# A change to a kernel

A Trainium2 kernel in raw Bass. Each change is traced through the code before it is run; then its result is given, and at the end why.

## The inputs

From the reference program:

~~~python
D_MODEL = 1024
BATCH = 1
SEQ = 256
DEPTH = 1
RET_WIDTH = D_MODEL
RET_HEADS = 8
RET_HEAD_DIM = RET_WIDTH // RET_HEADS
RET_CHUNK = 128
ROPE_BASE = 10000.0
LRU_WIDTH = D_MODEL
LRU_BLOCKS = 8
LRU_BLOCK_DIM = LRU_WIDTH // LRU_BLOCKS
LRU_C = 8.0
CONV_WIDTH = 4
MIX_WIDTH = RET_WIDTH + LRU_WIDTH
IN_SPLITS = (RET_WIDTH, 2 * RET_WIDTH, 3 * RET_WIDTH, 4 * RET_WIDTH, 4 * RET_WIDTH + LRU_WIDTH)
IN_WIDTH = 4 * RET_WIDTH + 2 * LRU_WIDTH
NORM_EPS = 1e-6
DEPTH_2 = 2
CTX_LEN = 256
GRID_W = 64
N_BRANCH = 3
BRANCH_W = D_MODEL // 2
HEAD_DIM = 64
ML_HEADS = 4
ML_HEAD_DIM = BRANCH_W // ML_HEADS
ML_CHUNK = 64
GQA_HEADS = BRANCH_W // HEAD_DIM
GQA_KV_HEADS = 2
GQA_GROUP = GQA_HEADS // GQA_KV_HEADS
NA_HEADS = BRANCH_W // HEAD_DIM
NA_WIN_R = 8
NA_WIN_C = 16
Q_BLOCK = 128
ROPE_THETA = 10000.0
FFN_DIM = ((8 * D_MODEL // 3 + 127) // 128) * 128
CONV_K = 3
EPS = 1e-6
IN_SPLITS_2 = tuple(sum(IN_SIZES[:i + 1]) for i in range(len(IN_SIZES) - 1))
def setup_inputs(seed=0):
    out = dict(first_inputs(seed))
    for name, value in second_inputs(seed + 1).items():
        if name != "x":
            out[name + "_2"] = value
    return out
def setup_inputs(seed=0):
    import zlib
    import numpy as np
    out = dict(_drawn_inputs(seed))
    spreads = {}
    factors = {'conv_b': 2.829,
     'gate_a_b': 34.225,
     'gate_x_b': 23.445,
     'g_post_ffn_2': 2.762,
     'g_ml_out_2': 3.097,
     'g_q_2': 8.0,
     'g_k_2': 8.0,
     'na_rpb_2': 25.557,
     'conv_b_2': 5.458}
    for name, (base, spread) in spreads.items():
        noise = np.random.default_rng([zlib.crc32(name.encode()), seed]).standard_normal(out[name].shape)
        drawn = base * np.exp(spread * noise) if base else spread * noise
        out[name] = jnp.asarray(drawn.astype(out[name].dtype))
    for name, factor in factors.items():
        out[name] = (out[name] * factor).astype(out[name].dtype)
    return out
~~~

## The kernel

This version passes the check below. Parts that the changes do not touch are left out, as marked.

~~~python
from contextlib import ExitStack
import numpy as np
import concourse.bass as bass
from concourse import mybir
F32 = mybir.dt.float32
F32R = mybir.dt.float32r
ACT = mybir.ActivationFunctionType
ALU = mybir.AluOpType
AX = mybir.AxisListType
P = 128
D = 1024
KD = D // P
# ... lines 13 to 15 left out
COLS = 512
KP = 2
RING = 4
RET_EVERY, RET_SKIP, GA_EVERY, ML_EVERY, GA_SKIP, GATE_EVERY = 4, 2, 1, 1, 6, 2
# ... lines 20 to 33 left out
LAYERS = 2
# ... lines 35 to 111 left out
def build(nc, wst, mods_in, c_in, x_in, ctx_in, vec_in, tab_in, rot_in, decay_in, gatew_in, rowg_in, gout_in, bias_in, out, plan,
# ... lines 113 to 146 left out
    S = R
# ... lines 148 to 199 left out
    rs = small("rs", [P, 64])
    att = small("att", [P, 4, 4])
    eps = small("eps", [P, 1])
# ... lines 203 to 239 left out
    def normed_pair(x, l, which, gi, p):
        of = groups(l, which)[gi]
# ... lines 242 to 294 left out
    bank = [es.enter_context(nc.psum_tensor(f"bank{b}", [P, 512], F32)) for b in range(8)]
# ... lines 296 to 321 left out
        def next(self, key):
            self.n += 1
            plan[(self.name, key)] = (self.name, self.n)
            return self.sem, 1
# ... lines 326 to 374 left out
    post_ms = Counter("post_ms")
# ... lines 376 to 402 left out
    stat_ready = Counter("stat_ready")
# ... lines 404 to 420 left out
    def take(pe, key, pool="rot"):
# ... lines 422 to 433 left out
    def psum(key):
        return bank[plan.get(("bank", key), (0, 1))[0]]
    def filled_at(key):
        kind, b, n, _ = plan.get(("filled", key), ("bank", 0, 1, 0))
        return bank_filled[b] if kind == "bank" else piece_used, n
# ... lines 439 to 442 left out
        last = l == LAYERS - 1
# ... lines 444 to 454 left out
    class Steps:
# ... lines 456 to 458 left out
        def next(self):
            return self.tell(self.chain, self.chain.n)
        def tell(self, counter, key):
            inc = counter.next(key)
            self.at = counter.name, counter.n
            return inc
        def drain(self, key):
            b, n = plan.get(("bank", key), (0, 1))
            self.at = f"bank_drained{b}", n
            return bank_drained[b], 1
        def last(self):
            return by_name[self.at[0]], self.at[1]
        def mark(self, counter, key):
            plan[(counter.name, key)] = self.at
    A, W = Steps("act_chain"), Steps("dve_chain")
    with nc.Block() as block:
        @block.sync
        def _(sp):
# ... lines 477 to 485 left out
            def load_gain(l, which):
# ... lines 487 to 491 left out
                for c in range(2 if l == 0 else 1):
                    row = gain_rows[gain_index(l, which), c, :, :].rearrange("k p -> (k p)").unsqueeze(0)
                    sp.dma_start(dst[:, 1 - c, :], row.to_broadcast([P, D])).then_inc(gain_loaded, 16)
            store_at, load_at = {}, {}
            for l in range(LAYERS):
# ... lines 497 to 499 left out
                load_at[piece("w_down", l, 0) + 5] = l, "ffn"
            after = mod_after()
            m = 0
            for p in range(NPIECES):
# ... lines 504 to 521 left out
                while m < len(after) and after[m] <= p:
                    slot, _, earlier = mod_place(m)
                    if earlier is not None:
                        sp.wait_ge(mod_used, earlier + 1)
                    sp.dma_start(mod_slot[slot], mods_in[m]).then_inc(mod_loaded[slot], 16)
                    m += 1
# ... lines 528 to 534 stand in the diff
                at = pieces[0]
                order = [([p], banks) for p in range(n - RING if by_bank else n)]
                if by_bank:
                    order += [(range(n - RING, n), [bank_]) for bank_ in banks]
                for some, of in order:
                    for p in some:
                        s = (at + p) % RING
                        pieces[0] = at + p + 1
                        if of[0][0] == banks[0][0]:
# ... lines 544 to 547 left out
                        for key, subs in of:
                            if key not in held:
                                held[key] = take(pe, key, pool) if opens else psum(key)
                            for i, (oc, wc, xcols) in enumerate(subs):
                                for kk in range(KP):
                                    k = p * KP + kk
                                    for t, (w, x) in enumerate(((w_hi, x_hi), (w_hi, x_lo), (w_lo, x_hi))):
                                        wa, xa = w[:, s, kk, wc], tokens(x, first_k + k, xcols)
                                        st, mv_ = (wa, xa) if weights_stationary else (xa, wa)
                                        mm = pe.matmul(held[key][:, oc], st, mv_,
                                                       start=(opens and k == 0 and t == 0 and i == 0),
                                                       stop=(closes and k == tiles - 1 and t == 2), skip_group_check=True)
                            if key == banks[-1][0]:
                                mm.then_inc(piece_used, 1)
                                if p == n - 1 and closes:
                                    plan[("filled", key)] = ("piece", 0, at + n, at + n)
                            elif p == n - 1 and closes:
                                mm.then_inc(*filled(key))
                                b, count = plan[("filled", key)][1:3]
# ... lines 567 to 573 stand in the diff
                per = 512 // nt
                return [((key, g), [(slice(j * nt, (j + 1) * nt), slice((g * per + j) * P, (g * per + j + 1) * P), xs)
                                    for j in range(per)]) for g in range(n // per)]
            def gemm_T(key, xs, x_hi, x_lo, n=4, tiles=KD, **more):
                gemm(blocks_T(key, n, None, xs), tiles, x_hi, x_lo, True, **more)
            def gemm_tok(key, tts, x_hi, x_lo, tiles=KD, cols=COLS, at=0, **more):
                per = 512 // cols
                banks = []
                for g in range(len(tts) // per):
                    banks.append(((key, g), [(slice(j * cols, (j + 1) * cols), slice(at, at + cols),
                                              slice(tts[g * per + j] * P, (tts[g * per + j] + 1) * P)) for j in range(per)]))
                gemm(banks, tiles, x_hi, x_lo, False, **more)
# ... lines 586 to 609 left out
            def ret_scores(h):
# ... lines 611 to 615 left out
                mm.then_inc(*filled(("rs", h)))
            def ret_out(h):
                pe.wait_ge(*drained_at(("rs", h)))
# ... lines 619 to 630 left out
            def norm_T(l, which, gi, pool="rot"):
                of = groups(l, which)[gi]
                if not by_rows(l, which):
                    for t in of:
                        pe.wait_ge(*diag_ready.at((l, which, t)))
                for p in range(KD // 2):
                    if p % 2 == 0 and by_rows(l, which):
                        for t in of:
                            pe.wait_ge(*(right_ready if p else left_ready).at((l, which, t)))
                    ps = take(pe, ("nT", l, which, gi, p), pool)
                    for j in range(2):
                        k = 2 * p + j
                        for n, t in enumerate(of):
                            o = (j * len(of) + n) * P
                            if by_rows(l, which):
                                mm = pe.transpose(ps[:, o:o + P], rows_of(l, which, t)[:, k * P:(k + 1) * P], ident)
                            else:
                                mm = pe.matmul(ps[:, o:o + P], resid[t // 2][:, t % 2, k * P:(k + 1) * P], diag[:, t, :],
                                               start=True, stop=True)
                    mm.then_inc(*filled(("nT", l, which, gi, p)))
                if gi and which == "ffn" and l != LAYERS - 1:
                    turn["rot"] -= KD // 2
            def gemm_by_groups(banks, l, which):
# ... lines 654 to 657 left out
                for gi, of in enumerate(groups(l, which)):
                    a, b = of[0] * P, (of[-1] + 1) * P
                    for p in range(n):
# ... lines 661 to 667 left out
                        for key, pool_, subs, stationary in banks:
# ... lines 669 to 671 left out
                            for oc, wc, xc in mine:
                                x0, x1 = max(a, xc.start), min(b, xc.stop)
                                o = slice(oc.start + x0 - xc.start, oc.start + x1 - xc.start) if stationary else oc
                                for kk in range(KP):
                                    k = p * KP + kk
                                    for t, (w, x) in enumerate(((w_hi, hT_hi), (w_hi, hT_lo), (w_lo, hT_hi))):
                                        opens = key not in held
# ... lines 679 to 751 left out
            early = Beside(retention_early(), RET_EVERY, 0)
# ... lines 753 to 777 left out
            for l in range(LAYERS):
# ... lines 779 to 850 left out
                gemm_by_groups(first, l, "mix")
# ... lines 852 to 941 left out
                na = Beside(attention("na", nv, nprob), NA_EVERY[l], NA_SKIP[l])
                merge(0, na)
                merge(1, na)
                na.finish()
# ... lines 946 to 955 stand in the diff
                    for g in range(2):
                        ps = take(pe, (("up", l, 0), g))
                        for j in range(2):
                            for n, t in enumerate(q_tts):
# ... lines 960 to 963 left out
                if last:
                    gemm_by_groups([((("upt", l), t), "acc", [(slice(0, COLS), slice(0, COLS), slice(t * P, (t + 1) * P))], False)
                                    for t in q_tts], l, "ffn")
                    turned = Beside(turn_up())
                else:
                    up = blocks_T(("up", l, 0), 4, None, qs)
                    gemm_by_groups([(key, "acc" if g < 2 else "rot", subs, True) for g, (key, subs) in enumerate(up)], l, "ffn")
# ... lines 971 to 973 left out
                for c in range(2):
                    gemm_tok(("down", l, c), q_tts, fT_hi, fT_lo, tiles=FB, by_bank=c == 1,
# ... lines 976 to 978 left out
        def _(act):
            a = nc.scalar
            def split_hi(upto):
                while hi_done[0] < min(upto, NPIECES):
                    p = hi_done[0]
                    act.wait_ge(raw_loaded[p % RING], 16 * (p // RING + 1))
                    if p >= RING:
                        act.wait_ge(piece_used, p - RING + 1)
                    used = slice(0, USED_COLS[p])
                    a.activation(w_hi[:, p % RING, :, used], w_raw[:, p % RING, :].rearrange("p (k n) -> p k n", k=KP)[:, :, used],
                                 ACT.Copy).then_inc(hi_ready, 1)
                    hi_done[0] += 1
# ... lines 991 to 994 left out
            a.activation(rs[:, 60:61], eps[:], ACT.Sqrt).then_inc(*A.next())
# ... lines 996 to 999 left out
            a.activation(rs[:, 0:2], ss[:, 0:2], ACT.Sqrt, scale=1.0 / D, bias=eps[:]).then_inc(*A.tell(root_ready, "b1"))
            act.wait_ge(vec_loaded, 16)
            for g in range(KD // 2):
                split_hi(g + 1)
                act.wait_ge(*filled_at(("xT", g)))
# ... lines 1005 to 1017 left out
            def lru_in(c):
                for g in range(2):
                    key = (("in", c), g)
                    ahead(key)
                    act.wait_ge(*filled_at(key))
# ... lines 1023 to 1026 left out
            def lru_gate(n):
                key = ("gate", n)
                ahead(key)
                act.wait_ge(*filled_at(key))
                a.activation(lru_r[:, n, :], psum(key)[:, 0:T], ACT.Sigmoid, bias=V("gate_a_b", n)).then_inc(*A.next())
                a.activation(lru_i[:, n, :], psum(key)[:, T:2 * T], ACT.Sigmoid, bias=V("gate_x_b", n)).then_inc(*A.drain(key))
            def swap(c, dst, i):
                for g in range(2):
                    key = (("in", c), g)
                    ahead(key)
                    act.wait_ge(*filled_at(key))
# ... lines 1038 to 1041 left out
            def silu_T(c):
                for g in range(2):
                    key = (("in", c), g)
                    ahead(key)
                    act.wait_ge(*filled_at(key))
                    b = 4 * (c - 6) + 2 * g
                    a.activation(glT[:, b:b + 2, :], psum(key)[:].rearrange("p (b t) -> p b t", b=2), ACT.Silu)\
                        .then_inc(*A.drain(key))
            def tok(c, dst, func):
                half = slice(0, COLS) if c < 6 else slice(COLS, D)
                for g in range(2):
                    key = (("in", c), g)
                    ahead(key)
                    act.wait_ge(*filled_at(key))
                    a.activation(dst[:, g, half], psum(key)[:], func).then_inc(*A.drain(key))
            def ret_sqrt(h):
                ahead(("ro", h))
                act.wait_ge(*ret_var.at(h))
                a.activation(bnst[:, h % 2, 6:8], bnst[:, 2 + h % 2, 0:2], ACT.Sqrt).then_inc(*A.tell(ret_root, h))
            def ret_mix(h):
                ahead(("ry", h))
                act.wait_ge(*filled_at(("ry", h)))
# ... lines 1064 to 1088 left out
            a.activation(xc[:], xc[:], ACT.Sqrt, bias=1.0).then_inc(*A.tell(lru_mult, 0))
# ... lines 1090 to 1117 left out
            act.wait_ge(*drained_at(("rs", HEADS - 1)))
# ... lines 1119 to 1139 left out
            def norm_hi(l, which, gi, p):
                act.wait_ge(*hT_tmp_ready.at((l, which, gi, p)))
                if shared(l, which):
                    o = 0 if which == "mix" else 3
                    key, of = ("nT", l, which, gi, p), groups(l, which)[gi]
                    s = 1 - of[0] // 2
                    a.activation(ntmp_pair(l, which, gi, p)[:, 0, :], psum(key)[:, 0:len(of) * P], ACT.Identity,
                                 scale=scol[:, 2 * p, s:s + 1], bias=modT[:, l, 8 * o + 2 * p, s:s + 1]).then_inc(*A.drain(key))
                    act.wait_ge(*A.last())
                a.activation(normed_pair(hT_hi, l, which, gi, p), ntmp_pair(l, which, gi, p), ACT.Copy)\
                    .then_inc(*A.tell(hT_hi_ready, (l, which, gi, p)))
            for t in range(NT):
                norm_left(0, "mix", t)
            split_hi(LAST_OUT + 2)
            for p in range(KD // 2):
                norm_hi(0, "mix", 0, p)
                if p in (1, 2):
                    split_hi(LAST_OUT + 2 + p)
            for t in range(NT):
                ahead((("out", 1), t))
                if t:
                    split_hi(LAST_OUT + 8)
# ... lines 1162 to 1164 left out
                a.activation(rs[:, t:t + 1], ss[:, t:t + 1], ACT.Sqrt, scale=1.0 / D, bias=eps[:])\
                    .then_inc(*A.tell(root_ready, ("b1out", t)))
                split_hi(LAST_OUT + 5)
                norm_root(0, "mix", 2 + t, sg[:, t, :])
                split_hi(LAST_OUT + 6)
                norm_left(0, "mix", 2 + t)
# ... lines 1171 to 1176 stand in the diff
                        final = c == 1 and nxt is not None and g == len(tts) - 1
                        o, junk = o_of(which, t), junk_of(which, t)
# ... lines 1179 to 1190 stand in the diff
                                act.wait_ge(*merged_ready.at((l, KD - 1)))
                            a.activation(o[:, 0:COLS], psum(key)[:], ACT.Copy).then_inc(*A.next())
                        act.wait_ge(*A.last())
# ... lines 1194 to 1205 stand in the diff
                                    norm_left(*nxt, tts[-2])
                            if nxt is not None:
                                if g == len(tts) - 2:
                                    split_hi(after + 1)
                                    if two:
                                        split_hi(after + 2)
                                        norm_hi(*nxt, 0, 0)
                                norm_root(*nxt, t, o)
                                if two and g < len(tts) - 2:
                                    norm_left(*nxt, t)
                            if final:
# ... lines 1217 to 1223 stand in the diff
                            if nxt is None:
                                act.wait_ge(*resid_ready.at(("end", t)))
                                act.dma_start(out[:, t - NT, :], resid[1][:, t - NT, :]).then_inc(out_stored, 16)
            for l in range(LAYERS):
                last = l == LAYERS - 1
# ... lines 1229 to 1233 left out
                def slots(keys, evacuate, tiles=KD, beside=None):
                    for p in range(tiles // KP):
                        for g, key in enumerate(keys):
                            if p == tiles // KP - 1:
                                ahead(key)
                                act.wait_ge(*filled_at(key))
# ... lines 1240 to 1242 left out
                def evac_T(key, dst, func=ACT.Copy, scale=1.0, nt=None, beside=None, halves=False):
                    nt = nt or nq
                    per = 512 // nt
                    def evacuate(g, key):
                        a.activation(dst[:, g * per:(g + 1) * per, TT - nt:TT],
                                     psum(key)[:].rearrange("p (b t) -> p b t", b=per), func, scale=scale)\
                            .then_inc(*(A.tell(qk_hi, key) if halves else A.drain(key)))
                    slots([(key, g) for g in range(4 // per)], evacuate, beside=beside)
                def evac_tok(key, ts, out_of, func=ACT.Copy, scale=1.0, beside=None):
                    def evacuate(g, key):
                        dst, src = out_of(ts[g], psum(key))
                        a.activation(dst, src, func, scale=scale).then_inc(*A.drain(key))
                    slots([(key, g) for g in range(len(ts))], evacuate, beside=beside)
                def attention(kind, y, prob):
                    def exponential(h, t):
# ... lines 1258 to 1261 left out
                        if h >= 4:
                            act.wait_ge(*filled_at((kind, "t", l, h - 4, t)))
                        elif t > q_tts[0]:
                            act.wait_ge(*filled_at((kind, "t", l, h - 4 + AH, t - 1)))
                        act.wait_ge(*neg_max.at((kind, l, h, t)))
                        a.activation(prob[:, prob_of(h, t), 0:keys(t)], psum((kind, "s", l, h, t))[:, 0:keys(t)], ACT.Exp,
                                     bias=att[:, h % 4, 0:1], accum_out=ss[:, 32 + t % 2 * AH + h:33 + t % 2 * AH + h])\
                            .then_inc(*A.drain((kind, "s", l, h, t)))
                        A.mark(exp_done, (kind, l, h, t))
                    def turned(h, t):
                        if h >= 4:
                            act.wait_ge(*probT_used.at((kind, l, h // 2 * 2 - 4, t)))
                        elif t > q_tts[0]:
                            act.wait_ge(*(filled_at((kind, "o", l, t - 1)) if h >= 2 else probT_used.at((kind, l, AH - 4, t - 1))))
                        ahead((kind, "t", l, h, t))
                        act.wait_ge(*filled_at((kind, "t", l, h, t)))
                        a.activation(turned_of(kind, h)[:, 0:keys(t)], psum((kind, "t", l, h, t))[:, 0:keys(t)], ACT.Copy)\
                            .then_inc(*A.drain((kind, "t", l, h, t)))
                    def result(t):
                        key = (kind, "o", l, t)
                        ahead(key)
                        act.wait_ge(*filled_at(key))
                        a.activation(y[:, :, t * P:(t + 1) * P], psum(key)[:].rearrange("p (j t) -> p j t", j=4), ACT.Copy)\
                            .then_inc(*A.drain(key))
# ... lines 1286 to 1304 left out
                for t in tts:
                    key = (("kv", l), t)
                    ahead(key)
                    act.wait_ge(*filled_at(key))
# ... lines 1309 to 1311 left out
                    for d in range(2):
                        at = 2 * P + 2 * MH * d
                        a.activation(acol[:, t, :, 32 * d:32 * d + MH],
                                     ps[:, at:at + 2 * MH].rearrange("p (j h) -> p j h", j=2), ACT.Copy)\
                            .then_inc(*(A.drain(key) if d else A.next()))
                A.mark(gates_ready, l)
                for g, t in enumerate(q_tts):
                    key = (("aq", l), g)
                    ahead(key)
                    act.wait_ge(*filled_at(key))
                    a.activation(aq[:, t, :], psum(key)[:], ACT.Copy).then_inc(*A.drain(key))
                for j, name in enumerate(("i_bias", "f_bias")):
                    key = ("gates", l, j)
                    ahead(key)
                    act.wait_ge(*filled_at(key))
                    a.activation(rows[0:G, j, :], psum(key)[0:G, :], ACT.Identity, bias=V(f"{name}{l}")[0:G])\
                        .then_inc(*A.drain(key))
# ... lines 1329 to 1337 left out
                a.activation(rs[:, 8:48], ss[:, 8:48], ACT.Sqrt).then_inc(*A.tell(qk_root, l))
                evac_T(("mq", l), mqT)
                def heads_hi():
                    for j in range(4):
                        key = ("gqT", l, j)
                        ahead(key)
                        act.wait_ge(*filled_at(key))
                        a.activation(gqT_hi[:, j, t0:TT], psum(key)[:, t0:TT], ACT.Copy).then_inc(*A.tell(qk_hi, key))
                        yield
                    for j in range(2):
                        key = ("gkT", l, j)
                        ahead(key)
                        act.wait_ge(*filled_at(key))
# ... lines 1351 to 1388 left out
                a.activation(rs[:, 8:24], ss[:, 8:24], ACT.Sqrt, scale=4.0).then_inc(*A.tell(ml_root, l))
                def mlstm_T():
                    for h in range(MH):
                        key = ("my", l, h)
                        ahead(key)
                        act.wait_ge(*filled_at(key))
# ... lines 1395 to 1398 left out
                def merge(b, beside=None):
                    per = 512 // nq
                    def gates(half):
                        def gate(g, key):
                            if b == 0:
                                if half == 0 and g == 0:
                                    act.wait_ge(*filled_at(("mh", l, MH - 1, 1, len(q_tts) // 2 - 1)))
# ... lines 1406 to 1414 left out
                            a.activation(dst, psum(key)[:].rearrange("p (b t) -> p b t", b=per), ACT.Tanh, scale=0.5)\
                                .then_inc(*A.drain(key))
# ... lines 1417 to 1421 left out
                    for half in range(2):
# ... lines 1423 to 1429 left out
                        if half == 1 and b < 2:
# ... lines 1431 to 1433 left out
                            act.wait_ge(*filled_at((("br", l, b, 1), 4 // per - 1)))
# ... lines 1435 to 1452 left out
                if last:
                    for t in q_tts:
                        key = (("upt", l), t)
                        ahead(key)
                        act.wait_ge(*filled_at(key))
                        a.activation(up_tok[:, t - NT, :], psum(key)[:], ACT.Copy).then_inc(*A.drain(key))
                for c in range(FB // 2 + lag):
                    if c < FB // 2:
                        for g in range(4 // per):
                            key = (("up", l, c), g)
                            ahead(key)
                            act.wait_ge(*filled_at(key))
# ... lines 1465 to 1486 left out
        def _(dve):
            v = nc.vector
            lo_done = [0]
            def split_lo(upto):
                while lo_done[0] < min(upto, NPIECES):
                    p = lo_done[0]
                    dve.wait_ge(hi_ready, p + 1)
                    used = slice(0, USED_COLS[p])
                    v.tensor_tensor(w_lo[:, p % RING, :, used], w_raw[:, p % RING, :].rearrange("p (k n) -> p k n", k=KP)[:, :, used],
                                    w_hi[:, p % RING, :, used].bitcast(F32), ALU.subtract).then_inc(lo_ready, 1)
                    lo_done[0] += 1
# ... lines 1498 to 1501 left out
            v.memset(eps[:], EPS).then_inc(*W.tell(eps_ready, 0))
# ... lines 1503 to 1506 left out
            v.reciprocal(rs[:, 2:4], rs[:, 0:2]).then_inc(*W.next())
# ... lines 1508 to 1513 left out
            for g in range(KD // 2):
# ... lines 1515 to 1517 left out
                for j in range(2):
                    k = 2 * g + j
                    v.scalar_tensor_tensor(xT_lo[:, k, :], ps[:, j * T:(j + 1) * T], V("norm_in_g", k),
                                           xT_hi[:, k, :].bitcast(F32), ALU.mult, ALU.subtract)\
                        .then_inc(*(W.drain(("xT", g)) if j else W.next()))
# ... lines 1523 to 1531 left out
            after = mod_after()
# ... lines 1533 to 1556 left out
            def rotate(key, dst, b, rotated, tk):
# ... lines 1558 to 1561 left out
                v.tensor_tensor(rot_tmp[:], ps, rot[:, 0, :].unsqueeze(1).to_broadcast([P, 2, T]), ALU.mult).then_inc(*W.drain(key))
# ... lines 1563 to 1567 left out
            def conv_pair(i):
# ... lines 1569 to 1571 left out
                for j in range(3):
# ... lines 1573 to 1575 left out
                    for n in (2 * i, 2 * i + 1):
                        ps = psum(key)[:, n % 2 * T:n % 2 * T + T - late]
                        v.scalar_tensor_tensor(xc[:, n, late:T], ps, V("conv_w", 8 * j + n), xc[:, n, late:T], ALU.mult, ALU.add)\
                            .then_inc(*(W.drain(key) if j == 2 and n % 2 else W.next()))
                for n in (2 * i, 2 * i + 1):
                    W.mark(conv_ready, n)
            def ret_decay(h):
                key = ("rs", h)
                ahead(key)
                dve.wait_ge(*filled_at(key))
                ps = psum(key)
                if h >= 2:
                    ahead(("ro", h - 2))
                    dve.wait_ge(*filled_at(("ro", h - 2)))
                v.tensor_tensor(sT[:, h % 2, 0:T], ps[:, 0:T], decay[:, h, :], ALU.mult).then_inc(*W.next())
                v.tensor_tensor(sT[:, h % 2, T:T + P], ps[:, T:T + P], decay[:, h, 0:P], ALU.mult).then_inc(*W.drain(key))
            def ret_stats(h):
                key = ("ro", h)
                ahead(key)
                dve.wait_ge(*filled_at(key))
# ... lines 1596 to 1609 left out
            def ret_normed(h):
# ... lines 1611 to 1616 left out
                if h >= 2:
                    ahead(("ry", h - 2))
                    dve.wait_ge(*filled_at(("ry", h - 2)))
                for t in range(NT):
                    v.tensor_scalar(onrm[:, h % 2, t * P:(t + 1) * P], ps[:, t * P:(t + 1) * P], mu[:, t:t + 1],
                                    bnst[:, 2 + h % 2, 2 + t:3 + t], ALU.subtract, ALU.mult)\
                        .then_inc(*(W.drain(key) if t == NT - 1 else W.next()))
# ... lines 1624 to 1627 left out
            def ret_lo(h):
                ahead(("ry", h))
                dve.wait_ge(*ret_hi.at(h))
                v.tensor_tensor(mix_lo[:, h, :], psum(("ry", h))[:, 0:T], mix_hi[:, h, :].bitcast(F32), ALU.subtract)\
                    .then_inc(*W.drain(("ry", h)))
# ... lines 1633 to 1787 left out
            def norm_tmp(l, which, gi, p):
                o = 0 if which == "mix" else 3
                key = ("nT", l, which, gi, p)
                of = groups(l, which)[gi]
                dve.wait_ge(*filled_at(key))
                s = 1 - of[0] // 2
                tmp = ntmp_pair(l, which, gi, p)
                for j in range(2):
                    k = 2 * p + j
                    if shared(l, which):
                        if j:
                            v.tensor_scalar(tmp[:, j, :], psum(key)[:, j * len(of) * P:(j + 1) * len(of) * P], scol[:, k, s:s + 1],
                                            modT[:, l, 8 * o + k, s:s + 1], ALU.mult, ALU.add)\
                                .then_inc(*W.tell(hT_tmp_ready, (l, which, gi, p)))
                    else:
                        v.tensor_scalar(tmp[:, j, :], psum(key)[:, j * len(of) * P:(j + 1) * len(of) * P], scol[:, k, s:s + 1],
                                        modT[:, l, 8 * o + k, s:s + 1], ALU.mult, ALU.add)\
                            .then_inc(*(W.drain(key) if j else W.next()))
                if not shared(l, which):
                    W.mark(hT_tmp_ready, (l, which, gi, p))
            def norm_lo(l, which, gi, p):
                dve.wait_ge(*hT_hi_ready.at((l, which, gi, p)))
                v.tensor_tensor(normed_pair(hT_lo, l, which, gi, p), ntmp_pair(l, which, gi, p),
                                normed_pair(hT_hi, l, which, gi, p).bitcast(F32), ALU.subtract)\
                    .then_inc(*W.tell(hT_ready, (l, which, gi, p)))
# ... lines 1813 to 1823 left out
            for p in range(KD // 2):
                norm_tmp(0, "mix", 0, p)
                if p < 2:
                    split_lo(LAST_OUT + 1 + p)
                norm_lo(0, "mix", 0, p)
                if p >= 2:
                    split_lo(LAST_OUT + 1 + p)
            for t in range(NT):
                for c in range(2):
# ... lines 1833 to 1836 left out
                    dve.wait_ge(*filled_at(key))
                    r = resid[1][:, t, c * COLS:(c + 1) * COLS]
                    v.tensor_tensor(r, psum(key)[:], r, ALU.add).then_inc(*W.drain(key))
                W.mark(h1_ready, t)
# ... lines 1841 to 1843 left out
                v.reciprocal(rs[:, 2 + t:3 + t], rs[:, t:t + 1]).then_inc(*W.next())
                dve.wait_ge(*W.last())
                v.scalar_tensor_tensor(resid[1][:, t, :], resid[1][:, t, :], rs[:, 2 + t:3 + t], gout_row[:],
                                       ALU.mult, ALU.mult).then_inc(*W.tell(resid_ready, (0, "mix", 2 + t)))
                split_lo(LAST_OUT + 5)
# ... lines 1849 to 1854 stand in the diff
                    if which == "ffn":
                        v.memset(acol[:], 0.0).then_inc(*W.tell(gates_clear, l + 1))
                    norm_gains(*nxt)
                    post_gains(*nxt)
                for g, t in enumerate(tts):
# ... lines 1860 to 1862 left out
                    v.tensor_tensor(o[:, 0:COLS], o[:, 0:COLS], gains[:, t // 2, 0:COLS], ALU.mult).then_inc(*W.next())
                for g, t in enumerate(tts):
                    key = ((w, l, 1), g)
                    o = o_of(which, t)
                    final = nxt is not None and g == len(tts) - 1
# ... lines 1868 to 1890 stand in the diff
                    dve.wait_ge(*W.last())
                    dve.wait_ge(*post_root.at((l, which, t)))
                    v.reciprocal(ss[:, 28 + t:29 + t], rs[:, 4 + t:5 + t]).then_inc(*W.next())
                    dve.wait_ge(*W.last())
                    r = resid[t // 2][:, t % 2, :]
                    if l == 0 and which == "mix" and t < 2:
                        dve.wait_ge(ctx_loaded, 32)
                    v.scalar_tensor_tensor(r, o, ss[:, 28 + t:29 + t], r, ALU.mult, ALU.add)\
# ... lines 1899 to 1904 stand in the diff
                        norm_tmp(*nxt, 0, 2)
                    if nxt is not None:
                        if g == len(tts) - 2:
                            if two:
                                norm_tmp(*nxt, 0, 0)
                            split_lo(after + 1)
                            if two:
                                norm_lo(*nxt, 0, 0)
                                norm_tmp(*nxt, 0, 1)
# ... lines 1914 to 1920 stand in the diff
                            norm_tmp(*nxt, 0, 3)
                        norm_lo(*nxt, 0, 3)
                        norm_second(*nxt)
            for l in range(LAYERS):
                last = l == LAYERS - 1
# ... lines 1926 to 1953 left out
                v.reciprocal(ss[:, 8:48], rs[:, 8:48]).then_inc(*W.next())
# ... lines 1955 to 2000 left out
                def attention(kind, prob):
# ... lines 2002 to 2005 left out
                    def maxes(h, t):
# ... lines 2007 to 2009 left out
                        dve.wait_ge(*filled_at(key))
# ... lines 2011 to 2019 left out
                    def scale(h, t):
                        dve.wait_ge(*exp_done.at((kind, l, h + 1, t)))
                        c = 32 + t % 2 * AH + h
                        v.reciprocal(rs[:, c:c + 2], ss[:, c:c + 2]).then_inc(*W.next())
                        dve.wait_ge(*W.last())
                        for i in range(2):
                            p_ = prob[:, prob_of(h + i, t), 0:keys(t)]
                            v.tensor_scalar(p_, p_, rs[:, c + i:c + i + 1], None, ALU.mult)                                .then_inc(*W.tell(scaled, (kind, l, h + i, t)))
# ... lines 2028 to 2045 left out
                def halves(key, lo, hi, scale=1.0):
                    dve.wait_ge(*qk_hi.at(key))
                    for j, (dst, src, cols) in enumerate(zip(lo, hi, range(0, 512, 512 // len(lo)))):
# ... lines 2049 to 2051 left out
                        ins.then_inc(*(W.drain(key) if j == len(lo) - 1 else W.next()))
                for j in range(4):
# ... lines 2054 to 2056 left out
                    v.tensor_tensor(gqT_lo[:, j, t0:TT], psum(key)[:, t0:TT], gqT_hi[:, j, t0:TT].bitcast(F32), ALU.subtract)\
                        .then_inc(*W.drain(key))
# ... lines 2059 to 2123 left out
                dve.wait_ge(*filled_at(key))
                v.tensor_copy(acol[:].rearrange("p t j g -> p (t j g)"), psum(key)[:, 0:8 * G]).then_inc(*W.drain(key))
                W.mark(acol_ready, l)
                v.memset(mv[:, :, :, P:P + 1], 1.0).then_inc(*W.next())
                def ml_exponents(h, d, s):
# ... lines 2129 to 2131 left out
                    dve.wait_ge(*filled_at(key))
                    if h:
                        ahead(("mh", l, h - 1, d, len(q_tts) // 2 - 1))
                        dve.wait_ge(*filled_at(("mh", l, h - 1, d, len(q_tts) // 2 - 1)))
# ... lines 2136 to 2143 left out
                    for n, (u0, u1, masked) in enumerate(ops):
# ... lines 2145 to 2148 left out
                        ins.then_inc(*(W.drain(key) if fin and s == 3 else W.next()))
                    W.mark(ml_e, (l, h, d, s))
                def ml_weights(h):
                    for s in range(4):
                        key = ("ms", l, h, s)
                        ahead(key)
                        dve.wait_ge(*filled_at(key))
                        parts = [(d, u0, u1) for d in range(2) for u0, u1 in ml_ranges(d, s, t0 // P)]
                        for n, (d, u0, u1) in enumerate(parts):
                            dve.wait_ge(*ml_exp.at((l, h, d, s)))
                            w_ = ml_w[:, d, s, u0:u1]
                            v.tensor_tensor(w_, psum(key)[:, u0:u1], w_, ALU.mult)\
                                .then_inc(*(W.drain(key) if n == len(parts) - 1 else W.next()))
                    W.mark(ml_w_ready, (l, h))
                def ml_norm(h, d):
                    for g in range(len(q_tts) // 2):
                        key = ("mh", l, h, d, g)
                        ahead(key)
                        dve.wait_ge(*filled_at(key))
# ... lines 2168 to 2170 left out
                        v.tensor_copy(rs[:, 48:50], ps[:, :, P]).then_inc(*W.next())
# ... lines 2172 to 2178 left out
                        v.reciprocal(rs[:, 50:52], rs[:, 52:54]).then_inc(*W.next())
                        dve.wait_ge(*W.last())
                        for j in range(2):
                            dst = ptmp[:, ta + j, h * P:(h + 1) * P]
                            if d == 0:
                                v.tensor_scalar(dst, ps[:, j, 0:P], rs[:, 50 + j:51 + j], None, ALU.mult)\
                                    .then_inc(*(W.drain(key) if j == 1 else W.next()))
                            else:
                                v.scalar_tensor_tensor(dst, ps[:, j, 0:P], rs[:, 50 + j:51 + j], dst, ALU.mult, ALU.add)\
                                    .then_inc(*(W.drain(key) if j == 1 else W.next()))
# ... lines 2189 to 2224 left out
                v.reciprocal(ss[:, 8:24], rs[:, 8:24]).then_inc(*W.next())
# ... lines 2226 to 2233 left out
                def mlstm_lo():
                    if l == 0:
                        dve.wait_ge(*W.last())
                    for h in range(MH):
# ... lines 2238 to 2240 left out
                        v.scalar_tensor_tensor(yT_lo[:, h, t0:TT], psum(key)[:, t0:TT], V(f"g_ml{l}", h),
                                               yT_hi[:, h, t0:TT].bitcast(F32), ALU.mult, ALU.subtract).then_inc(*W.drain(key))
# ... lines 2243 to 2251 left out
                def merge(b, beside=None):
                    per = 512 // nq
                    banks = 4 // per
# ... lines 2255 to 2295 left out
                def branch(b, half, g, per):
                    key = (("br", l, b, half), g)
                    ahead(key)
                    dve.wait_ge(*filled_at(key))
# ... lines 2300 to 2304 left out
                    if b == 0:
                        v.scalar_tensor_tensor(m, m, 1.0, ps, ALU.add, ALU.mult).then_inc(*W.drain(key))
# ... lines 2307 to 2490 left out
~~~

## The check

Each version is built for the chip and then run in the instruction-level simulator with its race detector on. The run must end, and the outputs must be finite and agree with the reference within bounds. A version can fail by a data race, a semaphore race, a deadlock, NaN or inf, wrong values, a read of memory that it has not written, or a refusal by the build. The simulator fills memory that was never written with NaN and refuses most reads of bytes that still belong to an earlier tile. The race detector takes semaphore waits and drains, with what follows from them, as order. Queue order serves between TensorE's matmuls and transposes, except in the row-tile case below; on another engine it does not order a compute instruction's write after an earlier compute instruction's read, whatever the distance. It also counts as data races, when nothing orders them, two engines on one PSUM bank and 32-partition quadrant, reads included; two matmuls from different row tiles of one tiling mode into one bank and quadrant; and two Pool instructions in which different Q7 cores both read or both write the same 16 partitions, the cores being counted from each operand's start partition. A wait on an engine's compute instruction covers its earlier compute instructions. Most reads of SBUF or PSUM bytes last written under another tensor's name are refused, padding included.

## Change 1, to the kernel above

~~~diff
--- before.py
+++ after.py
@@ -528,7 +528,7 @@
         @block.tensor
         def _(pe):
             def gemm(banks, tiles, x_hi, x_lo, weights_stationary, beside=None, inputs=None,
-                     by_bank=False, first_k=0, opens=True, closes=True, pool=None, within=None):
+                     by_bank=False, first_k=0, opens=True, closes=True, pool=None, within=None, before=2):
                 pool = pool or ("gemm" if beside else "rot")
                 held = {}
                 n = tiles // KP
@@ -567,7 +567,7 @@
                                 plan[("filled", key)] = ("bank", b, count, at + n - RING + 1 if by_bank else at + n)
                             if beside:
                                 beside.slot()
-                        if within and len(of) == 1 and of[0][0] == banks[-1][0] and p == n - 3:
+                        if within and len(of) == 1 and of[0][0] == banks[-1][0] and p == n - 1 - before:
                             within()
             def blocks_T(key, n, x, xs):
                 nt = xs.stop - xs.start
@@ -946,10 +946,8 @@
                 merge(2)
                 for c in range(2):
                     gemm_tok(("wo", l, c), q_tts, mg_hi, mg_lo, by_bank=c == 1,
-                             within=None if last or c == 0 else lambda: norm_T(0, "ffn", 0),
+                             within=None if c == 0 else lambda l=l: norm_T(l, "ffn", 0), before=1 if last else 2,
                              inputs=None if c else lambda p, l=l: merged_ready.at((l, KP * p + KP - 1)))
-                if last:
-                    norm_T(l, "ffn", 0)
                 def turn_up():
                     for t in q_tts:
                         pe.wait_ge(*drained_at((("upt", l), t)))
@@ -1171,6 +1169,7 @@
             for p in range(KD // 2):
                 norm_hi(0, "mix", 1, p)
             def output(l, which, w, tts, nxt):
+                last = l == LAYERS - 1
                 for c in range(2):
                     for g, t in enumerate(tts):
                         key = ((w, l, c), g)
@@ -1179,12 +1178,19 @@
                         two = nxt is not None and shared(*nxt)
                         if nxt is not None:
                             after = piece("w_up", l, 0) if which == "mix" else piece("w_in_2", l + 1, 0)
+                        early = final and last and which == "mix"
                         if final:
                             split_hi(after + 2)
                             if two:
                                 norm_hi(*nxt, 0, 1)
+                            if early:
+                                split_hi(after + 3)
+                                for p in range(2):
+                                    norm_hi(*nxt, 0, p)
                         else:
                             ahead(key)
+                        if c == 1 and g == 0:
+                            a.activation(rs[:, 60:61], eps[:], ACT.Sqrt).then_inc(*A.next())
                         act.wait_ge(*filled_at(key))
                         if c == 0:
                             if which == "mix" and g == 0:
@@ -1194,12 +1200,14 @@
                         a.activation(junk, psum(key)[:], ACT.Square, accum_out=ss[:, 8 + 2 * t + c:9 + 2 * t + c])\
                             .then_inc(*(A.tell(stat_ready, (l, which, t)) if c else A.drain(key)))
                         if c:
-                            if final and not two:
+                            if final and not two and not early:
                                 norm_hi(*nxt, 0, 0)
                             act.wait_ge(*post_ms.at((l, which, t)))
                             a.activation(rs[:, 4 + t:5 + t], ss[:, 24 + t:25 + t], ACT.Sqrt, scale=1.0 / D, bias=eps[:])\
                                 .then_inc(*A.tell(post_root, (l, which, t)))
-                            if final:
+                            if early:
+                                norm_hi(*nxt, 0, 2)
+                            elif final:
                                 split_hi(after + 3)
                                 norm_hi(*nxt, 0, 2 if two else 1)
                                 if two:
@@ -1217,7 +1225,7 @@
                                 if two:
                                     norm_left(*nxt, t)
                                 split_hi(after + 4)
-                                if not two:
+                                if not two and not early:
                                     norm_hi(*nxt, 0, 2)
                                 for gi, p in ((0, 3), (1, 0), (1, 1), (1, 2), (1, 3)):
                                     norm_hi(*nxt, gi, p)
@@ -1849,6 +1857,7 @@
                 norm_right(0, "mix", 2 + t)
             norm_second(0, "mix")
             def post(l, which, w, tts, gains, nxt):
+                last = l == LAYERS - 1
                 split_lo(piece("w_out_2" if which == "mix" else "w_down", l, 1) + RING - 1)
                 dve.wait_ge(gain_loaded, 16 * gain_loads(l, which))
                 if nxt is not None:
@@ -1868,23 +1877,35 @@
                     two = nxt is not None and shared(*nxt)
                     if nxt is not None:
                         after = piece("w_up", l, 0) if which == "mix" else piece("w_in_2", l + 1, 0)
+                    early = final and last and which == "mix"
+                    if early:
+                        norm_tmp(*nxt, 0, 0)
                     if final:
                         split_lo(after + 2)
                         if two:
                             norm_lo(*nxt, 0, 1)
                             norm_tmp(*nxt, 0, 2)
+                        elif not early:
+                            norm_tmp(*nxt, 0, 0)
                         else:
-                            norm_tmp(*nxt, 0, 0)
+                            norm_lo(*nxt, 0, 0)
+                            norm_tmp(*nxt, 0, 1)
+                            norm_lo(*nxt, 0, 1)
                     else:
                         ahead(key)
+                    dve.wait_ge(*filled_at(key))
+                    v.tensor_tensor(o[:, COLS:D], psum(key)[:], gains[:, t // 2, COLS:D], ALU.mult).then_inc(*W.next())
                     dve.wait_ge(*stat_ready.at((l, which, t)))
                     v.tensor_tensor(ss[:, 24 + t:25 + t], ss[:, 8 + 2 * t:9 + 2 * t], ss[:, 9 + 2 * t:10 + 2 * t], ALU.add)\
-                        .then_inc(*W.tell(post_ms, (l, which, t)))
-                    v.tensor_tensor(o[:, COLS:D], psum(key)[:], gains[:, t // 2, COLS:D], ALU.mult).then_inc(*W.drain(key))
+                        .then_inc(*W.drain(key))
+                    W.mark(post_ms, (l, which, t))
                     if final and two:
                         norm_right(*nxt, tts[-2])
                         split_lo(after + 3)
                         norm_lo(*nxt, 0, 2)
+                    elif early:
+                        split_lo(after + 3)
+                        norm_tmp(*nxt, 0, 2)
                     elif final:
                         norm_lo(*nxt, 0, 0)
                         norm_tmp(*nxt, 0, 1)
@@ -1899,6 +1920,8 @@
                         .then_inc(*W.tell(resid_ready, (*(nxt or ("end",)), t)))
                     if final and two:
                         norm_tmp(*nxt, 0, 3)
+                    elif early:
+                        norm_lo(*nxt, 0, 2)
                     elif final:
                         norm_lo(*nxt, 0, 1)
                         split_lo(after + 3)
@@ -1914,7 +1937,7 @@
                         if not (two and g == len(tts) - 2):
                             norm_right(*nxt, t)
                     if final:
-                        if not two:
+                        if not two and not early:
                             norm_lo(*nxt, 0, 2)
                         split_lo(after + 4)
                         if not two:
~~~

### Trace

1. Inventory of the diff, in order.
   - `gemm` gains `before=2`, and `within()` fires at `p == n - 1 - before` in place of `p == n - 3`.
   - The "wo" call now passes `within` for both layers at c=1, with `before=1` in the last. The separate `norm_T(l, "ffn", 0)` after the loop goes.
   - ACT `output`: adds `last` and `early`; early `norm_hi` calls for p=0,1 before the final Square; a new Sqrt from `eps` into `rs[:, 60:61]` at c=1, g=0; `norm_hi` p=2 moved after the `post_root` Sqrt.
   - DVE `post`: adds `early`; `norm_tmp`/`norm_lo` moved; the product `o[:, COLS:D] = psum(key) * gains` moved before the `stat_ready` wait, behind a new `filled_at(key)` wait. The drain increment moves to the `ss` addition, and `post_ms` becomes a mark on it.

2. The `within` arithmetic. For "wo", tiles=KD=8 and KP=2, so n=4. With by_bank, `range(n - RING)` is empty and each bank runs p=0..3 with `len(of) == 1`. For l=0, `before=2` fires at p=1, which is the old n-3=1. For l=1, `before=1` fires at p=2, after the third piece of the last bank. `lambda l=l` binds the layer, and `norm_T(0, ...)` is unchanged for l=0. So layer 0 on the TensorE side is as before.

3. Can the last layer stall? At p=2 of the final bank, `norm_T(1, "ffn", 0)` waits on the ready event of each tile in `groups(1, "ffn")[0]`, then takes four banks. If that group held tile 3, whose output half is still being accumulated, the wait could never be met. `groups` is left out. The consumers in `output` run `norm_hi(*nxt, 0, p)` before the final key's `filled_at`, which fits a group of earlier tiles only. The question stays open on unseen lines. It concerns layer 1 alone, after layer 0's output has run.

4. Split counters in the early path. ACT does `split_hi(after + 2)`, then `split_hi(after + 3)`, before `filled_at` of the final bank. `split_hi` waits `piece_used >= p - RING + 1`. With `after = piece("w_up", 1, 0)`, the highest piece split is after+2, needing piece after-2 used, plus one in count: `piece_used >= after - 1`. If w_up follows w_out_2 directly, after-1 is the final "wo" piece and after-2 its third piece. The third piece's increment `mm.then_inc(piece_used, 1)` precedes `within()`, so TensorE gives it without ACT's help. That wait is satisfiable, provided the piece order is as named; the plan lines are left out.

5. The early DVE order is `norm_tmp(0,0)`, `split_lo`, `norm_lo(0,0)`, `norm_tmp(0,1)`, `norm_lo(0,1)`. ACT's is `norm_hi(0,0)`, `norm_hi(0,1)`. Each `norm_hi` waits `hT_tmp_ready` and each `norm_lo` waits `hT_hi_ready`. For p=0, tmp precedes hi, which precedes lo, and p=1 is alike. `split_lo(after + 2)` between them needs `hi_ready` from ACT's `split_hi(after + 2)`, issued ahead of the `norm_hi` calls. No cycle forms there. After the final product, `norm_tmp(0,2)` comes before DVE waits `post_root`, and ACT issues the `post_root` Sqrt before `norm_hi(0,2)`. `norm_lo(0,2)` stands after that. This chain closes too, if `shared` is false for that stage; its body is not printed.

6. The new Sqrt reads `eps` [P,1] in SBUF and writes one column of `rs`. `eps` is written by the DVE memset at `eps_ready`, and an earlier Sqrt already used the same operands. Its earlier write to that column sits many waited `A.last()` points back. `A.next()` moves `A.at`, and the following `act.wait_ge(*A.last())` merely waits for this instruction. Operands are legal.

7. The moved product, at layer 0, which="mix", c=1, g=0, t=tts[0]. ACT's lines are `act.wait_ge(*filled_at(key))`, `act.wait_ge(*A.last())`, then `a.activation(junk, psum(key)[:], ACT.Square, accum_out=...)`, which tells `stat_ready`. DVE's key is `((w, l, 1), g)`, the same one. Its lines are now `dve.wait_ge(*filled_at(key))`, then `v.tensor_tensor(o[:, COLS:D], psum(key)[:], gains...)`, then `dve.wait_ge(*stat_ready.at((l, which, t)))`. Both read all 512 columns on 128 partitions of one bank.

8. Does anything order these two reads? For DVE after ACT, the only event would be `stat_ready`, and it now stands behind the product. For ACT after DVE, the event would be `post_ms` or the bank drain. ACT waits `post_ms` only after its Square, and the drain comes on the later `ss` addition. Between `filled_at` and the Square in the c=1 arm, the printed lines hold only the wait on ACT's own chain. `A.last()` names an ACT increment, so it says nothing about DVE. Both engines start from the same TensorE completion. The old text had DVE wait `stat_ready` first, and that closed the pair.

9. Are reads against reads harmless? No. The PSUM page of the Trainium skill states that a ScalarE read with a VectorE read on one bank and quadrant raises the collision error, reads included, and the check counts it likewise. All four quadrants are shared here. The pair recurs for each t of each `output`/`post` call, in final and plain trips alike, since the moved lines are outside every `if`.

10. Drain bookkeeping after the move. The addition's wait on `stat_ready` covers the Square, and its drain increment follows the product on DVE. An increment on the later instruction covers the earlier one by the check's rule, so the bank's release to TensorE is sound. `W.mark(post_ms, ...)` points to that drain count, which ACT can wait for. `ss` columns 8+2t and 9+2t are still read after `stat_ready`. These parts hold; they do not order the two readers.

11. Weighing. The unordered pair on the PSUM bank is certain by the wait graph and is met first in layer 0's "wo" output, tile 0, half 1. The open question on the last layer's `norm_T` lies later and rests on unseen `groups`. Values would likely remain right in the simulator, so the race detector is expected to report the ACT Square against the DVE product on that bank.

Verdict before the run: it fails with a data race (chance of passing: 3 in 100).

### Result

The version failed with a data race.

~~~text
PsumBankConflict: PSUM bank conflict (core 0): Activation READ(bank4) and the earlier DVE READ(bank4) both use PSUM bank 4, partitions 0-31, and nothing orders them: the earlier instruction is DVE instruction #1054 and engine Activation is only synchronized with DVE instructions through #1050.
Prior Instruction I-16968 : DVE TensorTensor wait:S[bank_filled4]>=62 out=[dt.float32@o_mix_77_set+512:[[4096, 128], [1, 512]]] in=[dt.float32@bank4_set:[[512, 128], [1, 512]], dt.float32@gain_mix_128_set+512:[[2048, 128], [1, 512]]] op=AluOpType.mult  update:S[dve_chain]++1
Current Instruction I-13343 : ACT Activation wait:S[act_chain]>=53 out=[dt.float32@junk_mix_130_set:[[2048, 128], [1, 512]], dt.float32@ss_122_set+9:[[64, 128], [1, 1]]] in=[dt.float32@bank4_set:[[512, 128], [1, 512]], 0, 1, 0] func=ActivationFunctionType.Square  update:S[stat_ready]++1
~~~

## Trying a fix

Steps 7 to 9 found this fault. The earlier instruction, DVE #1054, is the product that waits `bank_filled4`>=62; the current one is the ACT Square that waits only `act_chain`>=53 and raises `stat_ready`. Both read bank 4, and ACT is synchronized with DVE only through #1050. The repair puts the `stat_ready` wait before the product.

~~~diff
--- before.py
+++ after.py
@@ -1895,6 +1895,6 @@
                         ahead(key)
                     dve.wait_ge(*filled_at(key))
+                    dve.wait_ge(*stat_ready.at((l, which, t)))
                     v.tensor_tensor(o[:, COLS:D], psum(key)[:], gains[:, t // 2, COLS:D], ALU.mult).then_inc(*W.next())
-                    dve.wait_ge(*stat_ready.at((l, which, t)))
                     v.tensor_tensor(ss[:, 24 + t:25 + t], ss[:, 8 + 2 * t:9 + 2 * t], ss[:, 9 + 2 * t:10 + 2 * t], ALU.add)\
                         .then_inc(*W.drain(key))
~~~

`stat_ready` is raised by the Square itself, so the product now follows that read in every trip. No increment changes: the addition still releases the bank after both reads and stands for `post_ms`. ACT waits for nothing from this trip's DVE product before its Square, so no cycle is added. The remaining risk is a fault that the early stop hid, most likely in the last layer's early `norm_T` and `split_hi`, where `groups`, `take` and the buffer choices are left out. Chance of passing: 82 in 100.

The patched version passed the check.

The pass confirms that the `stat_ready` wait ahead of the product orders the two reads, and the check found no further fault behind the race. The patched version was not run on a chip. The patch cures the fault and gives up the overlap of product and Square; the product stays ahead of the `ss` addition.

## Why change 1 failed

The deciding rule is that two engines on one PSUM bank and 32-partition quadrant need an order between them, reads included. It stands in the message, the check and the Trainium skill's PSUM page. Before the change, the product came behind DVE's `stat_ready` wait. On a chip, reads that overlap would raise `PSUM_COLLISION` and mostly return wrong data; this kernel was not run on one.

The trace in hindsight. The verdict before the run was right. Steps 7 to 9 decided it and hold. Step 11's tile 0, half 1 agrees with the `ss` column 9 that the Square writes, as 8 + 2t + c with t = 0 and c = 1; layer 0 is only likely, since the message names no layer. The pass of the patched version, which keeps the changed `within`, the new Sqrt, the early splits and the moved drain, settles for the simulator the doubts of steps 3, 4, 5 and 6. Step 3 rested on the unprinted `groups`, step 4 on the unprinted piece order, step 5 on the unprinted `shared`, and step 6's claim about earlier waits on unprinted lines. It bears out step 10's drain bookkeeping as well.

To carry over. When a PSUM read is moved ahead of a wait on another engine, list every other engine's access, read or write, to the same bank and 32-partition quadrant. Find the wait, or chain of waits, that still orders the two, since read against read also collides.
